# A change to a kernel

A Trainium2 kernel in raw Bass. Each change is traced through the code before it is run; then its result is given, and at the end why.

## The inputs

From the reference program:

~~~python
D_MODEL = 1024
BATCH = 1
SEQ = 512
DEPTH = 1
SSM_WIDTH = 512
SSM_GROUP = 16
SSM_GROUPS = SSM_WIDTH // SSM_GROUP
SSM_STATE = 64
DT_MIN = 0.001
DT_MAX = 0.1
N_HEADS = 8
N_KV_HEADS = 2
HEAD_DIM = 64
Q_PER_KV = N_HEADS // N_KV_HEADS
ATTN_WIDTH = N_HEADS * HEAD_DIM
KV_WIDTH = N_KV_HEADS * HEAD_DIM
WINDOW = 128
BLOCK = 128
SPLITS = (SSM_WIDTH,
          SSM_WIDTH + ATTN_WIDTH,
          SSM_WIDTH + ATTN_WIDTH + KV_WIDTH,
          SSM_WIDTH + ATTN_WIDTH + 2 * KV_WIDTH,
          SSM_WIDTH + ATTN_WIDTH + 2 * KV_WIDTH + D_MODEL)
IN_COLS = SSM_WIDTH + ATTN_WIDTH + 2 * KV_WIDTH + 2 * D_MODEL
N_GROUPS = 4
EXPERTS_PER_GROUP = 4
N_EXPERTS = N_GROUPS * EXPERTS_PER_GROUP
TOP_K = 2
D_EXPERT = 256
EPS = 1e-6
NEG = -1e30
kernel_name = "hybrid_s5_swa_sink_hmoe"
~~~

The reference program's inputs, by name, type and shape:

~~~text
x: float32 [1, 512, 1024]
norm_mix: float32 [1, 1024]
w_in: float32 [1, 1024, 3328]
ssm_lam_re: float32 [1, 32, 64]
ssm_lam_im: float32 [1, 32, 64]
ssm_log_dt: float32 [1, 32]
ssm_b_re: float32 [1, 32, 64, 16]
ssm_b_im: float32 [1, 32, 64, 16]
ssm_c_re: float32 [1, 32, 16, 64]
ssm_c_im: float32 [1, 32, 16, 64]
ssm_d: float32 [1, 512]
w_ssm_glu_val: float32 [1, 512, 1024]
w_ssm_glu_gate: float32 [1, 512, 1024]
q_norm: float32 [1, 64]
k_norm: float32 [1, 64]
attn_sinks: float32 [1, 8]
w_attn_up: float32 [1, 512, 1024]
w_out: float32 [1, 1024, 1024]
norm_ffn: float32 [1, 1024]
w_coarse: float32 [1, 1024, 4]
w_fine: float32 [1, 1024, 16]
w_expert_up: float32 [1, 16, 1024, 512]
w_expert_down: float32 [1, 16, 256, 1024]
~~~

## The kernel

This version passes the check below. Parts that the changes do not touch are left out, as marked.

~~~python
import math
from contextlib import ExitStack
import concourse.bass as bass
from concourse import mybir
F32 = mybir.dt.float32
F32R = mybir.dt.float32r
I32 = mybir.dt.int32
U32 = mybir.dt.uint32
ALU = mybir.AluOpType
ACT = mybir.ActivationFunctionType
AX_X = mybir.AxisListType.X
P = 128
EPS = 1e-6
MAGIC = 1.5 * 2.0 ** 23
TWO_PI_HIGH = 6.28125
TWO_PI_LOW = 2.0 * math.pi - TWO_PI_HIGH
HIDE = 1e30
GELU_IN = math.sqrt(2.0 / math.pi)
GELU_CUBE = 0.044715
def hybrid_layer(nc, x, norm_mix, w_in, lam_re, lam_im, log_dt, b_re, b_im, c_re, c_im, d_skip,
                 w_glu_val, w_glu_gate, q_norm, k_norm, sinks, w_attn_up, w_out, norm_ffn,
                 w_coarse, w_fine, w_up, w_down, out):
    SEQ, D = x.shape[1], x.shape[2]
    DC = D // P
    TT = SEQ // P
    SSM_W = d_skip.shape[1]
    CT_ = SSM_W // P
    GROUPS, STATE = lam_re.shape[1], lam_re.shape[2]
    GCH = b_re.shape[3]
    ST = GROUPS * STATE // P
    SPC = ST // CT_
    SUB = 4
    CH = SEQ // SUB
    TCH = 2 * GCH
    HEADS, HD = sinks.shape[1], q_norm.shape[1]
    KVH = 2
    QPK = HEADS // KVH
    AW = HEADS * HD
    KW = KVH * HD
    NG = w_coarse.shape[2]
    NE = w_fine.shape[2]
    EPG = NE // NG
    DE = w_down.shape[2]
    UP_N = 2 * DE
    CAP = P
    MORE = SEQ // CAP - 1
    LISTS = [0, 2, NE // 2, NE]
    NQ = TT * KVH
    assert CH == P and TCH * SUB == P and SPC * TCH == P and HD * 2 == P and UP_N == 512
    h2_rows = nc.dram_tensor("h2_rows", [SEQ, D], F32, kind="Internal").ap()
    out_rows = out[0]
    with ExitStack() as ctx:
        def sb(name, shape, dt=F32):
            return ctx.enter_context(nc.sbuf_tensor(name, shape, dt))
        def sem(name):
            return ctx.enter_context(nc.semaphore(name))
        SLOT = DC * 512
        DOWN = 2 * D
        SSM_FLOATS = 2 * 512 + 2 * 512 + 2 * SPC * (SUB + 1) * TCH + 512 + 2 * 512 + 2 * 512 + 2 * 512 + 6 * 512
        PIECE = DC * 256
# ... lines 61 to 70 left out
        def part(name, start, size, /, **dims):
            o = at[name] + start
            v = arenas[0][:, o:o + size] if name in front else arenas[1][:, o - n_front:o - n_front + size]
            if dims:
                v = v.rearrange("row (%s) -> row %s" % (" ".join(dims), " ".join(dims)),
                                **{k: d for k, d in list(dims.items())[1:]})
            return v
        def rounded(name, where, start, shape):
            return nc.alloc_sbuf_tensor_at(name, shape, F32R, offset=arena_at + 4 * (at[where] + start))
# ... lines 80 to 88 left out
        m_high = rounded("m_high", "gs", 0, [P, DC, SEQ])
        m_low = rounded("m_low", "ga", 0, [P, DC, SEQ])
        down = [part("ssm", s * DOWN, DOWN, k=2, n=D) for s in range(4)]
        up_high = [rounded(f"up_high{s}", "gs", s * SLOT, [P, SLOT]) for s in range(2)]
# ... lines 93 to 110 left out
        def R(i):
            return part("att", i * P, P)[0:ST, :]
# ... lines 113 to 118 left out
        def spart(name, start=0, size=None, /, **dims):
            return part("ssm", ssm[name][0] + start, size or ssm[name][1], **dims)
        Bre, Bim = (spart(n, s=ST, c=TCH) for n in ("Bre", "Bim"))
        Cre, Cim = (spart(n, s=ST, c=TCH) for n in ("Cre", "Cim"))
        NCL = SPC * (SUB + 1) * TCH
# ... lines 124 to 139 left out
        act_e = [part("ssm", 4 * DOWN + 1024 + 256 * i, 256) for i in range(2)]
        pick = [rounded(f"pick{i}", "rot", 512 * i, [P, TT, CAP])[:] for i in range(2)]
        ident = sb("ident", [P, P])
        before = sb("before", [P, P])
# ... lines 144 to 187 left out
        def bank(name):
            return ctx.enter_context(nc.psum_tensor(name, [P, 512], F32))
        pj = [bank("pj0"), bank("pj1")]
        tp = [bank("tp0"), bank("tp1")]
        sc = [bank("sc0"), bank("sc1")]
# ... lines 193 to 228 left out
        mg_full, mg_act, mg_free, merged_done = (sem(n) for n in ("mg_full", "mg_act", "mg_free", "merged_done"))
        x2_done = sem("x2_done")
        n2_done, h2_scaled, h2T_done, lg_full = (sem(n) for n in ("n2_done", "h2_scaled", "h2T_done", "lg_full"))
        h2_stored = [sem(f"h2_stored{t}") for t in range(TT)]
# ... lines 233 to 239 left out
        up_high_done, up_low_done = sem("up_high_done"), sem("up_low_done")
# ... lines 241 to 267 left out
        def uses(order, key):
            n = order.index(key)
            return n, n % 2, n // 2
# ... lines 271 to 275 left out
        NP = len(pieces)
        P_U, P_QKV, P_G, P_M, P_OUT = 0, 2, 5, 5 + DC, 5 + 2 * DC
        NOUT = NP - P_OUT
        SPLITS = {0: P_QKV + 2, TT + 1: P_G}
        on_pool = [n for n in range(NP) if n == 0 or P_G < n < P_M]
        on_dve = [n for n in range(NP) if n not in on_pool]
        def split_place(n):
            if P_QKV < n < P_G:
                return 4 + n - P_QKV - 1
            return n % 2 if n < P_OUT + 2 else 2 + n % 2
        ring = [part(name, o, SLOT) for name, o in (places[split_place(P_OUT + e)] for e in range(4))]
        up_low = [rounded(f"up_low{e}", *places[split_place(P_OUT + e)], [P, SLOT]) for e in range(4)]
        def piece_size(n):
            return 3 * 512 if pieces[n][0] == "merge" else PIECE
        def piece_used(eng, n):
            if n < P_QKV:
                eng.wait_ge(pj_full, pj_order.index(("u", 2 * n + 1)) + 1)
            elif n < P_G:
                eng.wait_ge(pj_full, pj_order.index(("qkv", TT - 1 if n == P_QKV else 2 * TT - 1)) + 1)
            elif n < P_M:
                eng.wait_ge(pj_full, pj_order.index(("gate", 2 * (n - P_G) + 1)) + 1)
            elif n < P_OUT:
                eng.wait_ge(mg_full, 3 * (n - P_M + 1))
            else:
                eng.wait_ge(pj_full, n_pj + NOUT * (TT - 1) + (n - P_OUT) // 2 * 2 + 2)
        def low_ready(eng, n):
            if n in on_pool:
                eng.wait_ge(low_done_p, on_pool.index(n) + 1)
            else:
                eng.wait_ge(low_done_v, on_dve.index(n) + 1)
        def piece_loads(n):
            return sum(16 * (3 if pieces[j][0] == "merge" else 1) for j in range(n % 2, n + 1, 2))
        def split_high(n):
            nc.scalar.wait_ge(raw_loaded[n % 2], piece_loads(n))
            if n >= P_OUT + 2:
                piece_used(nc.scalar, P_OUT - 1)
            elif P_QKV < n < P_G:
                nc.scalar.wait_ge(tp_full, tp_order.index(("ct", 1)) + 1)
            elif n >= 2:
                piece_used(nc.scalar, n - 4 if P_G <= n < P_G + 2 else n - 2)
            z = piece_size(n)
            nc.scalar.activation(w_high[split_place(n)][:, 0:z], raw[n % 2][:, 0:z], ACT.Copy).then_inc(high_done, 1)
        def split_low(eng, n):
            eng.wait_ge(high_done, n + 1)
            z = piece_size(n)
            s = split_place(n)
            eng.tensor_tensor(w_low[s][:, 0:z], raw[n % 2][:, 0:z], w_high[s][:, 0:z].bitcast(F32), ALU.subtract
                              ).then_inc(low_done_p if n in on_pool else low_done_v, 1)
        def half(h):
            return slice(h * SLOT // 2, (h + 1) * SLOT // 2)
        def piece_w(n, /, **dims):
            z = piece_size(n)
            pat = "p (%s) -> p %s" % (" ".join(dims), " ".join(dims))
            return [w[split_place(n)][:, 0:z].rearrange(pat, **dims) for w in (w_high, w_low)]
        def zy_parts(dst):
            early = slice(0, SEQ - P)
            return [(dst[:, 0:CT_ - 1, :], zT[:, 0:CT_ - 1, :]), (dst[:, CT_:, early], qT[:, :, early]),
                    (dst[:, CT_:, SEQ - P:], qT[:, :, SEQ - P:]), (dst[:, CT_ - 1, :], zT[:, CT_ - 1, :])]
        def merge_banks(m):
            return [pj[0], sc[0], mb[0]] if m % 2 == 0 else [pj[1], sc[1], mb[1]]
        def merge_tmp(m):
            return part("att", (m % 2) * 1536, 1536, f=3, t=SEQ)
        def bc(v, shape):
            return v.broadcast_to(shape)
# ... lines 340 to 421 left out
        def _(g):
            n_pool = [0]
            def link(ins):
                n_pool[0] += 1
                ins.then_inc(pool_chain, 1)
                g.wait_ge(pool_chain, n_pool[0])
# ... lines 428 to 434 left out
            def inverse_root(dst, src, width, ready, n, done):
                g.wait_ge(ready, n)
                g.tensor_tensor(dst, src, half_col[:, 0:width], ALU.pow).then_inc(done, 1)
# ... lines 438 to 443 left out
            g.iota(slot_no[:], pattern=[[1, CAP]], base=0, channel_multiplier=0,
                   allow_small_or_imprecise_dtypes=True).then_inc(const_ready, 1)
            g.iota(tok_id[:], pattern=[[P, TT]], base=0, channel_multiplier=1,
                   allow_small_or_imprecise_dtypes=True).then_inc(const_ready, 1)
            g.iota(e_no[:], pattern=[[1, NE]], base=0, channel_multiplier=0,
                   allow_small_or_imprecise_dtypes=True).then_inc(const_ready, 1)
            g.iota(e_rev[:], pattern=[[-1, NE]], base=NE, channel_multiplier=0,
                   allow_small_or_imprecise_dtypes=True).then_inc(const_ready, 1)
            link(g.iota(dist_raw, pattern=[[1, 2 * P]], base=-P, channel_multiplier=-1,
                        allow_small_or_imprecise_dtypes=True))
            link(g.affine_select(out=dist_raw, in_=dist_raw, compare_op=ALU.is_ge, fill=-HIDE, base=P,
                                 pattern=[[-1, 2 * P]], channel_multiplier=1))
# ... lines 456 to 489 left out
            for j in range(2 * TT):
                H = KVH if j < TT else HEADS
# ... lines 492 to 499 left out
            def gather(e):
                if e >= 2:
                    g.wait_ge(xt_full, 2 * (e - 1))
                g.indirect_dma_start(xg[e % 2], None, h2_rows,
                                     bass.IndirectOffsetOnAxis(idx_all[:, e:e + 1], 0)).then_inc(gathered[e % 2], 16)
            def add_rows(e):
                g.wait_ge(y_scaled, 2 * (e + 1))
                if e:
                    g.wait_ge(y_added, 16 * e)
                g.indirect_dma_start(out_rows, bass.IndirectOffsetOnAxis(idx_all[:, e:e + 1], 0), y_out[e % 2], None,
                                     compute_op=ALU.add).then_inc(y_added, 16)
            for t in range(TT):
                g.wait_ge(h2_stored[t], 16)
            for e in range(NE):
                if e == 5:
                    g.wait_ge(x2_stored, 16 * TT)
                if e >= 5:
                    add_rows(e - 5)
                if e in LISTS:
                    g.wait_ge(idx_done, LISTS.index(e) + 1)
                gather(e)
            for e in range(NE - 5, NE):
# ... lines 522 to 536 left out
        def _(act):
# ... lines 538 to 562 left out
            for c in range(CT_):
                n, b, _ = uses(pj_order, ("u", c))
                act.wait_ge(pj_full, n + 1)
                act.activation(uT[:, c].rearrange("p j n -> p n j"), pj[b][:].rearrange("p (n j) -> p n j", j=SUB),
                               ACT.Copy).then_inc(pj_free[b], 1)
                act.wait_ge(pj_free[b], uses(pj_order, ("u", c))[2] + 1)
# ... lines 569 to 572 left out
            for j in range(2 * TT):
                n, b, _ = uses(pj_order, ("qkv", j))
                W = KW if j < TT else AW
                act.wait_ge(pj_full, n + 1)
                if j >= 2:
                    act.wait_ge(qk_norm, j - 1)
                act.activation(qk_sq[j % 2][:, 0:W // HD, :], pj[b][:, 0:W], ACT.Square).then_inc(qk_evac, 1)
                if j < TT:
                    act.activation(v_tok[:, j, :], pj[b][:, KW:2 * KW], ACT.Copy).then_inc(v_done, 1)
                act.activation(qk_raw[j % 2][:, 0:W // HD, :], pj[b][:, 0:W], ACT.Copy).then_inc(pj_free[b], 1)
                if j in SPLITS:
                    split_high(SPLITS[j])
            for h in range(HEADS):
                act.activation(slope_eye[:, h, :], ident[:], ACT.Copy, scale=2.0 ** (-8.0 * (h + 1) / HEADS)).then_inc(slopes_done, 1)
            def high_zy(n, ready, count):
                act.wait_ge(ready, count)
                dst, src = zy_parts(h_high)[n]
                act.activation(dst, src, ACT.Copy).then_inc(zy_high, 1)
            for i in range(2 * DC + 1):
                if i < 2 * DC:
                    n, b, used = uses(pj_order, ("gate", i))
                    act.wait_ge(pj_full, n + 1)
                    dst = ts_gate[:, i, :] if i < DC else ta_gate[:, i - DC, :]
                    act.activation(dst, pj[b][:], ACT.Tanh, scale=0.5).then_inc(pj_free[b], 1)
                    if i % 2 == 0:
                        split_high(P_G + 1 + i // 2)
# ... lines 599 to 625 left out
                if i % 2 == 0 and i >= 2:
# ... lines 627 to 630 left out
                    act.activation(qT[:, 2 * kv:2 * kv + 2, blk * P:(blk + 1) * P],
                                   pj[b][:, 0:2 * P].rearrange("p (h q) -> p h q", h=2), ACT.Copy).then_inc(pj_free[b], 1)
                    act.wait_ge(pj_free[b], uses(pj_order, ("av", a))[2] + 1)
                    act.sem_inc(av_done, 1)
                    if a == NQ - 1:
                        high_zy(2, av_done, NQ)
                if i % 2 == 0 and i < 2 * DC:
                    a = i // 2
                    W = 2 * P if a >= KVH else P
# ... lines 640 to 647 left out
                if i % 2 == 0 and i < 2 * DC:
                    a = i // 2
                    W = 2 * P if a >= KVH else P
# ... lines 651 to 677 left out
            def merged_high(m):
                act.wait_ge(merged_done, m + 1)
                act.activation(m_high[:, m, :], merge_tmp(m)[:, 1, :], ACT.Copy).then_inc(m_high_done, 1)
# ... lines 681 to 691 left out
            for t in range(TT):
                act.wait_ge(x2_done, NOUT * (t + 1))
                act.activation(part("att", t % 2 * D, D), x2[:, t, :], ACT.Square, accum_out=ssq[:, TT + t:TT + t + 1]).then_inc(sq_done, 1)
                if t >= 2:
# ... lines 696 to 702 left out
            def high_up(e4, e, rnd, h):
                if h == 0:
                    act.wait_ge(ring_loaded[e4], rnd * 16 + 16)
                    if not (isinstance(e, int) and e < 2):
                        act.wait_ge(up_full, e - 1)
                act.activation(up_high[e4 % 2][:, half(h)], ring[e4][:, half(h)], ACT.Copy).then_inc(up_high_done, 1)
            def high_rows(e4, e):
                for f in range(2):
                    act.wait_ge(xt_full, e * 2 + (f + 1))
                    act.activation(xt_high[e4 % 2][:, 4 * f:4 * f + 4, :], tp[f][:].rearrange("p (k n) -> p k n", k=4),
                                   ACT.Copy).then_inc(xt_high_done, 1)
            def turned_act(e4, e):
                act.wait_ge(at_full, e + 1)
                act.activation(actT[e4 % 2], sc[1][:, 0:2 * P].rearrange("p (k n) -> p k n", k=2), ACT.Copy).then_inc(at_done, 1)
            def rows_out(e4, e):
                b = e4 % 2
                if not (isinstance(e, int) and e < 2):
                    act.wait_ge(y_added, e * 16 - 16)
                act.wait_ge(dn_full, e + 1)
                for h in range(2):
                    act.activation(y_out[b][:, h * 512:(h + 1) * 512], mb[h][:], ACT.Copy,
                                   scale=gate_all[:, bass.ds(e, 1)]).then_inc(y_scaled, 1)
            def step(r, e, rnd, before=True, two_before=True, last=False):
                n4, nrnd = (r + 1) % 4, (rnd if r < 3 else rnd + 1)
                if not last:
                    high_up(n4, e + 1, nrnd, 0)
                if two_before:
                    rows_out((r + 2) % 4, e - 2)
                if not last:
                    high_up(n4, e + 1, nrnd, 1)
                if before:
                    turned_act((r + 3) % 4, e - 1)
                act.wait_ge(up_full, e + 1)
                act.activation(th_e[r % 2], pj[r % 2][:, 0:DE], ACT.Tanh, scale=0.5).then_inc(th_done, 1)
                if not last:
                    high_rows(n4, e + 1)
# ... lines 739 to 757 left out
            with act.If(over > 0):
                act.wait_ge(y_added, 16 * NE)
                with act.Fori(0, MORE) as j:
                    with act.Fori(0, NE) as e:
                        act.wait_ge(o_up, j * NE + e + 1)
                        act.activation(th_e[0], pj[0][:, 0:DE], ACT.Tanh, scale=0.5).then_inc(o_th, 1)
                        act.wait_ge(o_at, j * NE + e + 1)
                        act.activation(actT[0], sc[1][:, 0:2 * P].rearrange("p (k n) -> p k n", k=2), ACT.Copy).then_inc(o_atd, 1)
# ... lines 766 to 771 left out
        def _(v):
            n_dve = [0]
            def mark(ins):
                n_dve[0] += 1
                ins.then_inc(dve_chain, 1)
            def settle():
                v.wait_ge(dve_chain, n_dve[0])
            def link(ins):
                mark(ins)
                settle()
            tt, ts, stt = v.tensor_tensor, v.tensor_scalar, v.scalar_tensor_tensor
            def scale_tile(t):
                v.wait_ge(rstd_done, t + 1)
                stt(xn[:, t, :], x_in[:, t, :], rstd[:, t:t + 1], mix_gain, ALU.mult, ALU.mult).then_inc(xn_done, 1)
            def norm2(t):
                if t == 0:
                    v.wait_ge(ffn_gain_loaded, 16)
                    for n in range(NP - 2, NP):
                        low_ready(v, n)
                if t >= 2:
                    v.wait_ge(h2_scaled, t - 1)
                    v.wait_ge(tp_full, n_tp + 2 * (t - 1))
                v.wait_ge(x2_done, NOUT * (t + 1))
                tt(xg[t % 2], x2[:, t, :], ffn_gain, ALU.mult).then_inc(n2_done, 1)
                v.wait_ge(sq_done, TT + t + 1)
                mean_var(ssq[:, TT + t:TT + t + 1], D)
            def norm2_turned(t):
                if t >= 2:
                    v.wait_ge(lg_full, t - 1)
                for f in range(2):
                    v.wait_ge(tp_full, n_tp + 2 * t + f + 1)
                    v.tensor_copy(xgT[t % 2][:, 4 * f:4 * f + 4, :], tp[f][:].rearrange("p (k n) -> p k n", k=4)
                                  ).then_inc(h2T_done, 1)
            def mean_var(dst, n):
                ts(dst, dst, 1.0 / n, EPS, ALU.mult, ALU.add).then_inc(var_done, 1)
# ... lines 807 to 819 left out
            def turned_low(n):
                t, f = n // 2, n % 2
                _, b, _ = uses(tp_order, ("h", t, f))
                v.wait_ge(h_high_done, n + 1)
                hs = (slice(None), slice(4 * f, 4 * f + 4), slice(t * P, (t + 1) * P))
                tt(h_low[hs], tp[b][:].rearrange("p (k n) -> p k n", k=4), h_high[hs].bitcast(F32), ALU.subtract
                   ).then_inc(tp_free[b], 1)
# ... lines 827 to 877 left out
            def cmul(dst, a, b_, tmp):
                mark(tt(tmp(0), a[0], b_[0], ALU.mult))
                mark(tt(tmp(1), a[1], b_[1], ALU.mult))
                mark(tt(tmp(2), a[0], b_[1], ALU.mult))
                mark(tt(tmp(3), a[1], b_[0], ALU.mult))
                settle()
                mark(tt(dst[0], tmp(0), tmp(1), ALU.subtract))
                mark(tt(dst[1], tmp(2), tmp(3), ALU.add))
                settle()
# ... lines 887 to 924 left out
            def qk_variance(j):
                H = KVH if j < TT else HEADS
                v.wait_ge(qk_evac, j + 1)
                link(v.tensor_reduce(qss[:, j, 0:H], qk_sq[j % 2][:, 0:H, :], AX_X, ALU.add))
                ts(qss[:, j, 0:H], qss[:, j, 0:H], 1.0 / HD, EPS, ALU.mult, ALU.add).then_inc(qk_var, 1)
# ... lines 930 to 942 left out
            def qk_turned(j):
                n, b, used = uses(tp_order, ("qkt", j))
                v.wait_ge(tp_full, n + 1)
                t = j % TT
                nh = KVH if j < TT else HEADS // 2
                src = tp[b][:, 0:nh * P].rearrange("p (h n) -> p h n", h=nh)
                if j < TT:
                    v.tensor_copy(kT[:, :, t * P:(t + 1) * P], src).then_inc(tp_free[b], 1)
                else:
                    ts(qT[:, :, t * P:(t + 1) * P], src, qg[:, 2:3], None, ALU.mult).then_inc(tp_free[b], 1)
                v.wait_ge(tp_free[b], used + 1)
                v.sem_inc(qT_done, 1)
            def input_weights(c):
                s0 = slice(c * SPC, (c + 1) * SPC)
                if c:
                    v.wait_ge(tp_full, uses(tp_order, ("w", c - 1, 1))[0] + 1)
                br, bi = Bre[:, s0], Bim[:, s0]
                mark(v.tensor_copy(w1[:, 0, :, SUB - 1, :], br))
                mark(v.tensor_copy(w1[:, 1, :, SUB - 1, :], bi))
                J = SUB - 1
                a, b_ = (bc(pw_down[:, f, :, s0].rearrange("p j (s o) -> p s j o", o=1), [P, SPC, J, TCH]) for f in range(2))
                cmul((w1[:, 0, :, 0:J, :], w1[:, 1, :, 0:J, :]), (steps(br, J), steps(bi, J)), (a, b_), lambda k: lt(k, J))
                v.sem_inc(w1_done, 1)
            def steps(w, n):
                return bc(w.rearrange("p s (o c) -> p s o c", o=1), [P, SPC, n, TCH])
            def lt(k, n):
                m = tb[k + 1] if k < 3 else weight_tmp
                return m.rearrange("p s (j c) -> p s j c", j=SUB)[:, :, 0:n, :]
# ... lines 971 to 989 left out
            def score_max(a):
                blk, kv = a // KVH, a % KVH
                W = 2 * P if blk else P
# ... lines 993 to 1002 left out
            def softmax_sum(a):
                st = lambda i: smx[:, a % 2, i, :]
                v.wait_ge(exp_done, (QPK + 1) * (a + 1))
                link(tt(st(4), st(4), st(3), ALU.add))
                v.reciprocal(st(5), st(4)).then_inc(sum_ready, 1)
            def scan_tile(c):
# ... lines 1009 to 1012 left out
                X, Y = (mb[i][:].rearrange("p (q n) -> p q n", q=SPC) for i in range(2))
# ... lines 1014 to 1027 left out
                L = slice(0, CH - 1)
# ... lines 1029 to 1042 left out
            def low_zy(n):
                v.wait_ge(zy_high, n + 1)
                dst, src = zy_parts(h_low)[n]
                tt(dst, src, zy_parts(h_high)[n][0].bitcast(F32), ALU.subtract).then_inc(zy_low, 1)
# ... lines 1047 to 1096 left out
            def merged_low(m):
                v.wait_ge(m_high_done, m + 1)
                mark(tt(m_low[:, m, :], merge_tmp(m)[:, 1, :], m_high[:, m, :].bitcast(F32), ALU.subtract))
                settle()
                v.sem_inc(m_low_done, 1)
            v.wait_ge(gates_done, 2 * DC)
            for m in range(DC):
                G, V, A = merge_banks(m)
# ... lines 1105 to 1118 left out
            for t in range(TT):
                if t:
                    norm2(t - 1)
                for p_ in range(NOUT):
                    n = NOUT * t + p_
                    if t == 0 and p_ + 1 < NOUT:
                        split_low(v, P_OUT + p_ + 1)
                    xs = x2[:, t, p_ * 256:(p_ + 1) * 256]
                    if t == 0:
                        v.wait_ge(pj_full, n_pj + n + 1)
                        got = pj[n % 2][:, 0:256]
                    else:
                        v.wait_ge(pj_full, n_pj + NOUT * t + p_ // 2 * 2 + 2)
                        got = pj[p_ // 2][:, (1 - p_ % 2) * 256:(2 - p_ % 2) * 256]
                    stt(xs, got, 0.5, xs, ALU.mult, ALU.add).then_inc(x2_done, 1)
                    if t and p_ == NOUT // 2 - 1:
                        norm2_turned(t - 1)
            norm2(TT - 1)
# ... lines 1137 to 1150 left out
            def first_max(dst, src, top, n):
                link(tt(r(11, n), src, bc(col(top), [P, TT, n]), ALU.is_equal))
                link(tt(r(11, n), r(11, n), rev(n), ALU.mult))
                link(v.tensor_reduce(s_(15), r(11, n), AX_X, ALU.max))
                link(tt(dst, r(11, n), bc(col(15), [P, TT, n]), ALU.is_equal))
# ... lines 1156 to 1199 left out
            def fill_lists(k):
                lo, hi = LISTS[k], LISTS[k + 1]
                for e in range(lo, hi):
                    if e >= 2:
                        v.wait_ge(idx_full, e - 1)
                    tt(pick[e % 2], bc(slot_no[:].rearrange("p (o n) -> p o n", o=1), [P, TT, CAP]),
                       bc(pos[:, e, :].rearrange("p (t o) -> p t o", o=1), [P, TT, CAP]), ALU.is_equal).then_inc(pick_done, 1)
                v.wait_ge(idx_full, hi)
                c0 = 128 + 64 * (k // 2)
                got = sc[k % 2][:, c0:c0 + 4 * (hi - lo)].rearrange("p (e n) -> p e n", n=4)
                v.tensor_copy(idx_all[:, lo:hi], got[:, :, 0])
                v.tensor_reduce(gate_all[:, lo:hi], got[:, :, 1:3], AX_X, ALU.add).then_inc(idx_done, 1)
# ... lines 1212 to 1216 left out
            def low_rows(e4, e):
                for f in range(2):
                    v.wait_ge(xt_high_done, e * 2 + (f + 1))
                    fs = (slice(None), slice(4 * f, 4 * f + 4), slice(None))
                    tt(xt_low[e4 % 2][fs], tp[f][:].rearrange("p (k n) -> p k n", k=4), xt_high[e4 % 2][fs].bitcast(F32),
                       ALU.subtract).then_inc(xt_done, 1)
            def low_up(e4, e, h):
                v.wait_ge(up_high_done, e * 2 + (h + 1))
                tt(up_low[e4][:, half(h)], ring[e4][:, half(h)], up_high[e4 % 2][:, half(h)].bitcast(F32), ALU.subtract
                   ).then_inc(up_low_done, 1)
            def swiglu(e4, e):
                b = e4 % 2
                v.wait_ge(th_done, e + 1)
                stt(a1_e[b], th_e[b], 1.0, pj[b][:, 0:DE], ALU.add, ALU.mult).then_inc(act_done, 1)
                v.wait_ge(act_done, e * 2 + 1)
                stt(act_e[b], a1_e[b], 0.5, pj[b][:, DE:UP_N], ALU.mult, ALU.mult).then_inc(act_done, 1)
            def step(r, e, last=False):
                n4 = (r + 1) % 4
                if not last:
                    low_up(n4, e + 1, 0)
                    low_up(n4, e + 1, 1)
                    low_rows(n4, e + 1)
                swiglu(r, e)
# ... lines 1240 to 1253 left out
            with v.If(over > 0):
                v.wait_ge(y_added, 16 * NE)
                with v.Fori(0, MORE) as j:
# ... lines 1257 to 1259 left out
                    with v.Fori(0, NE) as e:
                        tt(pick[0], bc(slot_no[:].rearrange("p (o n) -> p o n", o=1), [P, TT, CAP]),
                           bc(pos[:, bass.ds(e, 1), :].rearrange("p e (t o) -> p (e t) o", o=1), [P, TT, CAP]),
                           ALU.is_equal).then_inc(o_pick, 1)
# ... lines 1264 to 1270 left out
                        v.wait_ge(o_th, j * NE + e + 1)
                        stt(a1_e[0], th_e[0], 1.0, pj[0][:, 0:DE], ALU.add, ALU.mult).then_inc(o_act, 1)
                        v.wait_ge(o_act, (j * NE + e) * 2 + 1)
                        stt(act_e[0], a1_e[0], 0.5, pj[0][:, DE:UP_N], ALU.mult, ALU.mult).then_inc(o_act, 1)
                        v.wait_ge(o_st, (j * NE + e + 1) * 16)
        @block.tensor
        def _(pe):
            def fill(order, frees, key):
                n, b, used = uses(order, key)
                if used:
                    pe.wait_ge(frees[b], used)
                return b
            pe.wait_ge(const_ready, 3)
            for t in range(TT):
                pe.wait_ge(xn_done, t + 1)
                for f in range(2):
# ... lines 1287 to 1289 left out
                    ins.then_inc(tp_full, 1)
            def product(dst, terms, first=True, last=True):
                for i, ((sh, sl), (mh, ml)) in enumerate(terms):
                    pe.matmul(dst, sh, mh, start=first and i == 0, stop=False)
                    pe.matmul(dst, sh, ml, start=False, stop=False)
                    ins = pe.matmul(dst, sl, mh, start=False, stop=last and i == len(terms) - 1)
                return ins
            def piece_ready(n):
                pe.wait_ge(high_done, n + 1)
                low_ready(pe, n)
# ... lines 1300 to 1303 left out
            for c in range(CT_):
# ... lines 1305 to 1308 left out
                c0 = c % 2 * P
                product(pj[b][:], [(both(w, k, slice(c0, c0 + P)), both(h_hl, k, slice(None))) for k in range(DC)]
                        ).then_inc(pj_full, 1)
                if c == 0:
# ... lines 1313 to 1322 left out
                            ins = pe.transpose(tp[b][:, g * P:(g + 1) * P], c_exp[:, f, g].rearrange("p g s -> p (g s)"), ident[:])
                        ins.then_inc(tp_full, 1)
            def turn_qk(j):
                pe.wait_ge(qk_norm, j + 1)
                b = fill(tp_order, tp_free, ("qkt", j))
                for k in range(KVH if j < TT else HEADS // 2):
                    ins = pe.transpose(tp[b][:, k * P:(k + 1) * P],
                                       qk_nrm[j % 2][:, 2 * k:2 * k + 2, :].rearrange("p h d -> p (h d)"), ident[:])
                ins.then_inc(tp_full, 1)
            for j in range(2 * TT):
                b = fill(pj_order, pj_free, ("qkv", j))
                tok = slice(j % TT * P, (j % TT + 1) * P)
                if j < TT:
                    if j == 0:
                        piece_ready(P_QKV)
                    dst, w, at_k = pj[b][:, 0:256], piece_w(P_QKV, k=DC, n=256), lambda w, k: both(w, k, slice(None))
                else:
                    if j == TT:
                        piece_ready(P_QKV + 1)
                        piece_ready(P_QKV + 2)
                    dst = pj[b][:].rearrange("p (s n) -> p s n", s=2)
                    w = [q_split[:, :, f].rearrange("p s (k n) -> p s k n", k=DC) for f in range(2)]
                    at_k = lambda w, k: both(w, slice(None), k, slice(None))
                product(dst, [(both(h_hl, k, tok), at_k(w, k)) for k in range(DC)]).then_inc(pj_full, 1)
                if j >= 2:
                    turn_qk(j - 2)
            def scores(a):
                blk, kv = a // KVH, a % KVH
                W = 2 * P if blk else P
                t0 = blk * P
                pe.wait_ge(qT_done, 2 * TT)
                pe.wait_ge(const_ready, 10)
                pe.wait_ge(slopes_done, HEADS)
                if a:
                    pe.wait_ge(exp_done, (QPK + 1) * a)
                for h in range(QPK):
                    hh = kv * QPK + h
                    ps = slice((hh % 2) * HD, (hh % 2) * HD + HD)
                    dst = sc[h % 2][:, (h // 2) * 2 * P:(h // 2) * 2 * P + W]
                    pe.matmul(dst, slope_eye[:, hh, :], neg_dist[:, 2 * P - W:], start=True, stop=False)
                    ins = pe.matmul(dst, qT[ps, hh // 2, t0:t0 + P], kT[ps, kv, t0 + P - W:t0 + P], start=False, stop=True)
                ins.then_inc(sc_full, 1)
            def turn_probs(a):
                blk = a // KVH
                pe.wait_ge(p_done, QPK * (a + 1))
                for f in range(2 if blk else 1):
                    b = fill(tp_order, tp_free, ("pt", a, f))
                    for h in range(QPK):
                        ins = pe.transpose(tp[b][:, h * P:(h + 1) * P], probs[a % 2][:, h, f * P:(f + 1) * P], ident[:])
                    ins.then_inc(tp_full, 1)
            n_pt = [0]
            def values(a):
                blk, kv = a // KVH, a % KVH
                nf = 2 if blk else 1
                n_pt[0] += nf
                pe.wait_ge(pT_done, n_pt[0])
                pe.wait_ge(v_done, TT)
                b = fill(pj_order, pj_free, ("av", a))
                ph = pT.rearrange("p f (a b) q -> p f b a q", b=2)
                for odd in range(2):
                    for f in range(nf):
                        ins = pe.matmul(pj[b][odd * HD:(odd + 1) * HD, 0:2 * P].rearrange("p (a q) -> p a q", a=2),
                                        v_tok[:, blk - nf + 1 + f, kv * HD:(kv + 1) * HD], ph[:, f, odd],
                                        start=f == 0, stop=f == nf - 1)
                ins.then_inc(pj_full, 1)
            def turn_input_weights(c):
                pe.wait_ge(w1_done, c + 1)
                for f in range(2):
                    b = fill(tp_order, tp_free, ("w", c, f))
                    for q in range(SPC):
                        ins = pe.transpose(tp[b][:, q * P:(q + 1) * P], w1[:, f, q].rearrange("p i c -> p (i c)"), ident[:])
                    ins.then_inc(tp_full, 1)
            def own_inputs(c):
                pe.wait_ge(cl_done, c + 1)
                b = fill(tp_order, tp_free, ("k", c))
                for q in range(SPC):
                    s = c * SPC + q
                    dst = tp[b][0:TCH, q * P:(q + 1) * P]
                    pe.matmul(dst, Bre[:, s, :], CLre[:, q, 0:SUB, :], start=True, stop=False)
                    ins = pe.matmul(dst, Bim[:, s, :], CLim[:, q, 0:SUB, :], start=False, stop=True)
                ins.then_inc(tp_full, 1)
            def chunk_inputs(c):
                pe.wait_ge(w1T_done, 2 * (c + 1))
                pe.wait_ge(u4_loaded, 16 * SUB * SPC)
                if c:
                    pe.wait_ge(yv_done, c)
                    pe.wait_ge(y_evac, c)
                for q in range(SPC):
                    for f in range(2):
                        ins = pe.matmul(mb[f][:, q * P:(q + 1) * P], w1T[:, f, q, :], u4[:, c * SPC + q, :], start=True, stop=True)
                ins.then_inc(bu_full, 1)
            def chunk_outputs(c):
                pe.wait_ge(S_done, c + 1)
                pe.wait_ge(toep_done, SUB * (c + 1))
                yb = mb[0][:].rearrange("p (j c) -> p j c", j=SUB)
                for q in range(SPC):
                    dst = yb[:, :, q * TCH:(q + 1) * TCH]
                    pe.matmul(dst, u4[:, c * SPC + q, :], toep[:, q, :], start=q == 0, stop=False, skip_group_check=True)
                for q in range(SPC):
                    dst = yb[:, :, q * TCH:(q + 1) * TCH]
                    pe.matmul(dst, Sre[:, q, :], CLre[:, q, 1:, :], start=False, stop=False, skip_group_check=True)
                    ins = pe.matmul(dst, Sim[:, q, :], CLim[:, q, 1:, :], start=False, stop=q == SPC - 1, skip_group_check=True)
                ins.then_inc(y_full, 1)
            def turn_outputs(c):
                pe.wait_ge(y_evac, c + 1)
                yt = tb[0].rearrange("p q n -> p (q n)")
                for j in range(SUB):
                    ins = pe.transpose(mb[1][:, j * P:(j + 1) * P], yt[:, j * P:(j + 1) * P], ident[:])
                ins.then_inc(z_full, 1)
            for i in range(2 * DC + 1):
                if i < 2 * DC:
                    if i % 2 == 0:
                        piece_ready(P_G + i // 2)
                    w = piece_w(P_G + i // 2, k=DC, n=256)
                    b = fill(pj_order, pj_free, ("gate", i))
                    c0 = i % 2 * P
                    product(pj[b][:], [(both(w, k, slice(c0, c0 + P)), both(h_hl, k, slice(None))) for k in range(DC)]
                            ).then_inc(pj_full, 1)
                if i == 0:
                    for j in range(2 * TT - 2, 2 * TT):
                        turn_qk(j)
                if i % 4 == 0 and i >= 4:
                    turn_outputs(i // 4 - 1)
                if i % 4 == 0 and i < 2 * DC:
                    turn_input_weights(i // 4)
                if i % 4 == 1:
                    chunk_inputs(i // 4)
                if i % 4 == 2:
                    own_inputs(i // 4)
                if i % 2 == 0 and i < 2 * DC:
                    scores(i // 2)
                if i % 2 == 1:
                    if i % 4 == 3:
                        chunk_outputs(i // 4)
                    turn_probs(i // 2)
                if i % 2 == 0 and i >= 2:
                    values(i // 2 - 1)
            pe.wait_ge(gates_done, 2 * DC)
            pe.wait_ge(exp_done, (QPK + 1) * NQ)
            for m in range(DC):
                if m >= 2:
                    pe.wait_ge(mg_free, m - 1)
                piece_ready(P_M + m)
                w = piece_w(P_M + m, f=3, k=4, n=P)
                G, V, A = merge_banks(m)
                early = CT_ - 1 if m == 0 else 0
                if early:
                    pe.wait_ge(zy_low, 1)
                    for f, dst in ((0, G), (1, V)):
                        product(dst[:], [(both(w, f, k, slice(None)), both(h_hl, k, slice(None))) for k in range(early)], last=False)
                for f, dst, k0, done in ((2, A, CT_, 0), (0, G, 0, early), (1, V, 0, early)):
                    if m == 0:
                        pe.wait_ge(zy_low, 3 if f == 2 else 4)
                    product(dst[:], [(both(w, f, k, slice(None)), both(h_hl, k0 + k, slice(None))) for k in range(done, 4)],
                            first=not done).then_inc(mg_full, 1)
            m_hl = (m_high, m_low)
            def turn_norm2(t):
                pe.wait_ge(n2_done, t + 1)
                if t:
                    pe.wait_ge(h2T_done, 2 * t)
                else:
                    for b in range(2):
                        pe.wait_ge(tp_free[b], (n_tp + 1 - b) // 2)
                for f in range(2):
                    for k in range(4):
                        ins = pe.transpose(tp[f][:, k * P:(k + 1) * P], xg[t % 2][:, (4 * f + k) * P:(4 * f + k + 1) * P], ident[:])
                    ins.then_inc(tp_full, 1)
            def router(t):
                pe.wait_ge(h2T_done, 2 * (t + 1))
                for k in range(DC):
                    ins = pe.matmul(sc[0][:, t * (NG + NE):(t + 1) * (NG + NE)], xgT[t % 2][:, k, :], rw[:, k, :],
                                    start=k == 0, stop=k == DC - 1)
                ins.then_inc(lg_full, 1)
            for t in range(TT):
                for p_ in range(NOUT):
                    if t == 0:
                        piece_ready(P_OUT + p_)
                    w = piece_w(P_OUT + p_, k=DC, n=256)
                    n = NOUT * t + p_
                    tok = slice(t * P, (t + 1) * P)
                    if t == 0:
                        if n >= 2:
                            pe.wait_ge(x2_done, n - 1)
                        for k in range(DC):
                            if n == 0:
                                pe.wait_ge(m_low_done, k + 1)
                            ins = product(pj[n % 2][:, 0:256], [(both(m_hl, k, tok), both(w, k, slice(None)))],
                                          k == 0, k == DC - 1)
                        ins.then_inc(pj_full, 1)
                    elif p_ % 2 == 0:
                        pe.wait_ge(x2_done, n - 1 if n == NOUT else n - 2)
                        w2 = [x[:, p_ // 2].rearrange("p s (k n) -> p s k n", k=DC) for x in (out_high, out_low)]
                        product(pj[p_ // 2][:].rearrange("p (s n) -> p s n", s=2),
                                [(both(m_hl, k, tok), both(w2, slice(None), k, slice(None))) for k in range(DC)]).then_inc(pj_full, 2)
                    if t and p_ == NOUT // 2 - 1:
                        turn_norm2(t - 1)
                    if t and p_ == NOUT - 1:
                        router(t - 1)
            turn_norm2(TT - 1)
            router(TT - 1)
            pe.wait_ge(r_pe, 1)
            pe.wait_ge(const_ready, 10)
            flat = lambda i: rt[:, i].rearrange("p t e -> p (t e)")
            pe.matmul(sc[0][:, 0:TT * NE], before[:], flat(6), start=True, stop=False)
            pe.matmul(sc[0][:, 0:TT * NE], ones[:], flat(7), start=False, stop=True).then_inc(lg_full, 1)
            pe.matmul(mb[0][:, 0:NE], ones[:], cnt[:], start=True, stop=True).then_inc(lg_full, 1)
            pe.wait_ge(route_done, 1)
            def place_lists(lo, hi):
                for e in range(lo, hi):
                    place_list(e)
            def place_list(e):
                k = sum(e >= lo for lo in LISTS[1:])
                c0 = 128 + 64 * (k // 2) + 4 * (e - LISTS[k])
                pe.wait_ge(pick_done, e + 1)
                for t in range(TT):
                    ins = pe.matmul(sc[k % 2][:, c0:c0 + 4], pick[e % 2][:, t, :], tg[:, e, t, :], start=t == 0, stop=t == TT - 1)
                ins.then_inc(idx_full, 1)
            def turn_rows(e4, e, n_rows):
                pe.wait_ge(gathered[e4 % 2], n_rows)
                for f in range(2):
                    if not (isinstance(e, int) and e == 0):
                        pe.wait_ge(xt_done, e * 2 + (f - 1))
                    for k in range(4):
                        ins = pe.transpose(tp[f][:, k * P:(k + 1) * P], xg[e4 % 2][:, (4 * f + k) * P:(4 * f + k + 1) * P], ident[:])
                    ins.then_inc(xt_full, 1)
            def up(e4, e):
                pe.wait_ge(xt_done, (e + 1) * 2)
                if not (isinstance(e, int) and e < 2):
                    pe.wait_ge(act_done, e * 2 - 2)
                w = [x[:].rearrange("p (k n) -> p k n", k=DC) for x in (up_high[e4 % 2], up_low[e4])]
                for h in range(2):
                    pe.wait_ge(up_low_done, e * 2 + (h + 1))
                    for k in range(h * DC // 2, (h + 1) * DC // 2):
                        xs, ws = both((xt_high[e4 % 2], xt_low[e4 % 2]), k), both(w, k)
                        pe.matmul(pj[e4 % 2][:], xs[0], ws[0], start=k == 0, stop=False)
                        pe.matmul(pj[e4 % 2][:], xs[0], ws[1], start=False, stop=False)
                        ins = pe.matmul(pj[e4 % 2][:], xs[1], ws[0], start=False, stop=k == DC - 1)
                ins.then_inc(up_full, 1)
            def turn_act(n4, e):
                e4 = (n4 + 3) % 4
                pe.wait_ge(act_done, (e + 1) * 2)
                if not (isinstance(e, int) and e == 0):
                    pe.wait_ge(at_done, e)
                for k in range(2):
                    ins = pe.transpose(sc[1][:, k * P:(k + 1) * P], act_e[e4 % 2][:, k * P:(k + 1) * P], ident[:])
                ins.then_inc(at_full, 1)
            def down_(e4, e, rnd):
                pe.wait_ge(at_done, e + 1)
                pe.wait_ge(down_loaded[e4], rnd * 16 + 16)
                if not (isinstance(e, int) and e == 0):
                    pe.wait_ge(y_scaled, e * 2)
                for h in range(2):
                    for k in range(2):
                        ins = pe.matmul(mb[h][:], actT[e4 % 2][:, k, :], down[e4][:, k, h * 512:(h + 1) * 512], start=k == 0, stop=k == 1)
                ins.then_inc(dn_full, 1)
            def step(e4, e, rnd, first=False, lists=False, last=False):
                up(e4, e)
                if lists:
                    pe.wait_ge(idx_done, 2)
                    place_lists(LISTS[2], NE)
                if not first:
                    turn_act(e4, e - 1)
                if not last:
                    n4 = (e4 + 1) % 4
                    turn_rows(n4, e + 1, (rnd if e4 < 3 else rnd + 1) * 32 + (16 * (n4 // 2) + 16))
                if not first:
                    p4 = (e4 + 3) % 4
                    down_(p4, e - 1, rnd if e4 else rnd - 1)
            place_lists(0, LISTS[2])
            turn_rows(0, 0, 16)
            for e in range(4):
                step(e, e, 0, first=e == 0, lists=e == 3)
            with pe.Fori(0, NE // 4 - 2) as i:
                for r in range(4):
                    step(r, i * 4 + (r + 4), i + 1)
            for e in range(NE - 4, NE):
                step(e % 4, e, e // 4, last=e == NE - 1)
            turn_act(0, NE - 1)
            down_(3, NE - 1, NE // 4 - 1)
            pe.wait_ge(dn_full, NE)
            pe.sem_inc(o_dn, 1)
            pe.wait_ge(flag_done, 1)
            over = pe.value_load(flag[0:1, 0:1], min_val=0, max_val=1)
            with pe.If(over > 0):
                w = ring[0].rearrange("p (k n) -> p k n", k=DC)
                with pe.Fori(0, MORE) as j:
                    with pe.Fori(0, NE) as e:
                        b = j * NE + e
                        pe.wait_ge(o_pick, b + 1)
                        for t in range(TT):
                            ins = pe.matmul(sc[0][:, 128:132], pick[0][:, t, :],
                                            tg[:, bass.ds(e, 1), t, :].rearrange("p e n -> p (e n)"), start=t == 0, stop=t == TT - 1)
                        ins.then_inc(o_idxf, 1)
                        pe.wait_ge(o_gath, (b + 1) * 16)
                        for k in range(DC):
                            ins = pe.transpose(tp[k // 4][:, (k % 4) * P:(k % 4 + 1) * P], xg[0][:, k * P:(k + 1) * P], ident[:])
                        ins.then_inc(o_xt, 1)
                        pe.wait_ge(o_xtd, (b + 1) * 2)
                        pe.wait_ge(o_w, (b + 1) * 32)
                        for k in range(DC):
                            ins = pe.matmul(pj[0][:], xgT[0][:, k, :], w[:, k, :], start=k == 0, stop=k == DC - 1)
                        ins.then_inc(o_up, 1)
                        pe.wait_ge(o_act, (b + 1) * 2)
                        for k in range(2):
                            ins = pe.transpose(sc[1][:, k * P:(k + 1) * P], act_e[0][:, k * P:(k + 1) * P], ident[:])
                        ins.then_inc(o_at, 1)
                        pe.wait_ge(o_atd, b + 1)
                        for h in range(2):
                            for k in range(2):
                                ins = pe.matmul(mb[h][:], actT[0][:, k, :], down[0][:, k, h * 512:(h + 1) * 512], start=k == 0, stop=k == 1)
                        ins.then_inc(o_dn, 1)
_INS = ['x', 'norm_mix', 'w_in', 'ssm_lam_re', 'ssm_lam_im', 'ssm_log_dt', 'ssm_b_re', 'ssm_b_im', 'ssm_c_re',
        'ssm_c_im', 'ssm_d', 'w_ssm_glu_val', 'w_ssm_glu_gate', 'q_norm', 'k_norm', 'attn_sinks', 'w_attn_up',
        'w_out', 'norm_ffn', 'w_coarse', 'w_fine', 'w_expert_up', 'w_expert_down']
_OUTS = [((1, 512, 1024), 'float32')]
def kernel(**inputs):
    import numpy as _np
    import concourse.bacc as _bacc
    from concourse import mybir as _mybir
    from concourse.bass_utils import run_bass_kernel_spmd as _run
    nc = _bacc.Bacc("TRN2", target_bir_lowering=False, num_devices=1)
    arrays, args = {}, []
    for name in _INS:
        a = _np.ascontiguousarray(inputs[name])
        arrays[f"in_{name}_dram"] = a
        args.append(nc.dram_tensor(f"in_{name}_dram", a.shape, _mybir.dt.from_np(a.dtype), kind="ExternalInput").ap())
    for i, (shape, dtype) in enumerate(_OUTS):
        dt = _mybir.dt.from_np(_np.dtype(dtype))
        args.append(nc.dram_tensor(f"out_{i}_dram", shape, dt, kind="ExternalOutput").ap())
    hybrid_layer(nc, *args)
    r = _run(nc, [arrays], core_ids=[0])
    got = tuple(r.results[0][f"out_{i}_dram"] for i in range(len(_OUTS)))
    return got[0]
~~~

## The check

Each version is built for the chip and then run in the instruction-level simulator with its race detector on. The run must end, and the outputs must be finite and agree with the reference within bounds. A version can fail by a data race, a semaphore race, a deadlock, NaN or inf, wrong values, a read of memory that it has not written, or a refusal by the build. The simulator fills memory that was never written with NaN and refuses most reads of bytes that still belong to an earlier tile.

## Change 1, to the kernel above

~~~diff
--- before.py
+++ after.py
@@ -1520,16 +1520,24 @@
                         router(t - 1)
             turn_norm2(TT - 1)
             router(TT - 1)
+            def keep_busy(n, held):
+                for _ in range(n):
+                    pe.matmul(pj[1][:], held[:, 0:P], held, start=True, stop=True)
+            pe.wait_ge(x2_done, NOUT * TT)
+            keep_busy(14, m_low[:, 0, :])
             pe.wait_ge(r_pe, 1)
             pe.wait_ge(const_ready, 10)
             flat = lambda i: rt[:, i].rearrange("p t e -> p (t e)")
             pe.matmul(sc[0][:, 0:TT * NE], before[:], flat(6), start=True, stop=False)
             pe.matmul(sc[0][:, 0:TT * NE], ones[:], flat(7), start=False, stop=True).then_inc(lg_full, 1)
             pe.matmul(mb[0][:, 0:NE], ones[:], cnt[:], start=True, stop=True).then_inc(lg_full, 1)
+            keep_busy(9, m_low[:, 0, :])
             pe.wait_ge(route_done, 1)
             def place_lists(lo, hi):
                 for e in range(lo, hi):
                     place_list(e)
+                    if e < LISTS[2]:
+                        keep_busy(2, m_low[:, 0, :])
             def place_list(e):
                 k = sum(e >= lo for lo in LISTS[1:])
                 c0 = 128 + 64 * (k // 2) + 4 * (e - LISTS[k])
@@ -1590,6 +1598,7 @@
                     down_(p4, e - 1, rnd if e4 else rnd - 1)
             place_lists(0, LISTS[2])
             turn_rows(0, 0, 16)
+            keep_busy(9, pick[1].rearrange("p t n -> p (t n)"))
             for e in range(4):
                 step(e, e, 0, first=e == 0, lists=e == 3)
             with pe.Fori(0, NE // 4 - 2) as i:
~~~

### Trace

1. Hunk by hunk.
- `keep_busy(n, held)` is new: it writes the whole bank `pj[1]` and increments nothing.
- A wait on `x2_done` for `NOUT * TT`, then 14 matmuls on `m_low[:, 0, :]`.
- Nine more on `m_low`, before `route_done`.
- Two more on `m_low` after each list with `e < LISTS[2]`.
- Nine on `pick[1]`, after `turn_rows(0, 0, 16)` and before `step(0, ...)`.

2. Operands. `m_low` is F32R `[P, DC, SEQ]`, so `m_low[:, 0, :]` is `[128, 512]` and `held[:, 0:P]` is `[128, 128]`. The product is 128 x 512 fp32, 2 KiB per partition: one bank. `pick[i]` ends in `[:]`, hence is an AP; `p t n -> p (t n)` merges 4 x 128 into 512. Both operands are F32R, as in `product`. Legal.

3. Can the added wait block? NOUT = 4 (`ring` has one slot per output piece and P_OUT + 4 = NP fits the four `x2` slices of 256), TT = 4, so the target is 16. `turn_norm2(3)` already waits `n2_done` 4, and `norm2(3)` increments that only after `x2_done` 16. The wait is already met. It adds no cycle.

4. Is `pj[1]` free? Its last reader before the change is `stt(xs, got, ...)` at t=3, p_=3, which takes `x2_done` to 16. The wait covers that VectorE read, so there is no bank collision. The next user is `up(1, 1)`, on the same engine, whose first matmul has start true: it clears the bits and overwrites. The Trainium skill's PSUM page states that matmuls start and complete in program order. `up(0, 0)` uses `pj[0]`. Readers of `pj[1]` wait `up_full` 2, after every filler.

5. Could a filler run while `pj[1]` holds expert data? `place_lists(LISTS[2], NE)` runs in `step(3, ...)` after `up(3, 3)`, when `pj[1]` holds expert 3. NE = 16, LISTS = [0, 2, 8, 16], so e runs 8..15 and `if e < LISTS[2]` is false each time. For e = 0..7 no expert product exists yet. Closed.

6. Who writes `m_low` first? `merged_low` does, and `pe.wait_ge(m_low_done, k + 1)` reached 8 in the first output product. Initialised and finite.

7. Who overwrites `m_low` later? `up_high1` starts at `gs` + 4096 floats, and `m_high` occupies 8 x 512 = 4096 from `gs`. If `ga` follows `gs`, `up_high[1]` is `m_low`. Can ScalarE's `high_up(1, 1, ...)` run during the fillers? For e=1 it waits only for `ring_loaded`, not `up_full`, so its place in ScalarE's program decides. It belongs to ScalarE `step(0, 0, ...)`, which then waits `up_full` 1. `up(0, 0)` needs `xt_done` 2, which needs `xt_high_done` 2, from `high_rows(0, 0)`. That call must therefore precede ScalarE's `step(0)`, or the original would stop. It waits `xt_full` 1 and 2, issued by `turn_rows(0, 0, 16)` after every `m_low` filler. The overwrite is ordered.

8. Other possible occupants of `ga`. `up_high[0]` starts at `gs` and spans just 4096 floats. `norm2(0)` writes `xg` and `norm2_turned(0)` writes `xgT` while t=1 products still read `m_low`, so the passing layout must keep those apart from it. `down` is in `ssm`, `pick` in `rot`. The `places` table and router scratch placement are left out. The output weights held at the `places` slots coexist with `m_low`; the exact span of each slot is not printed.

9. `pick[1]` reads. The last write before them is for e=7, and `place_list(7)` waited `pick_done` 8: written. The next writer is e=9 in `fill_lists(2)`, which waits only `idx_full` 8, incremented before these fillers. Is that a write-after-read race?

10. VectorE's order decides. The same `fill_lists(2)` call at e=10 waits `idx_full` 9, from `place_list(8)`, which TensorE reaches only after `up(3, 3)`. That product waits `act_done` 2*3-2 = 4, so VectorE's `swiglu(0, 0)` and `swiglu(1, 1)` must come before the call; otherwise the original deadlocks. `swiglu(0, 0)` waits `th_done` 1, whose ScalarE instruction waits `up_full` 1, whose matmul follows the nine fillers and completes after them. So the e=9 write is ordered. The overflow path writes `pick[0]`, much later.

11. Neighbours. The `sc[0]` and `mb[0]` products keep their own increments, and `pj[1]` is a different bank. No threshold changes, since the fillers increment nothing; results of `pj[1]` are never consumed.

12. Weighing. No failure follows from the printed lines. The riskiest access is `pick[1]` against the e=9 write, closed by `act_done` 4 through `th_done` and `up_full`; next is `m_low` against `up_high[1]`, closed by `xt_full` 2. The remaining doubt is the unprinted arena layout. The forecast is a pass.

Verdict before the run: it passes the check (chance of passing: 88 in 100).

### Result

The version passed the check. It also gave the right result on a Trainium2 chip.

## Why change 1 passed

A near version failed with a data race:

~~~text
RaceCondition: Single-core race (core 0)
WRITE(up_high1_56) without proper synchronization with prior op READ(m_low_54) which is PE instruction #1734, but this WRITE is only synchronized with PE instructions through #1725.
Prior Instruction I-5164 :  PE Matmult out=[dt.float32@pj1_set:[[512, 128], [1, 512]]] in=[dt.float32r@m_low_54_set+512:[[4096, 128], [1, 512]], dt.float32r@m_low_54_set:[[4096, 128], [1, 128]]] start_tensor_calc=True stop_tensor_calc=True tile_size=(128, 128) tile_position=(0, 0) 
[cut]
~~~

From that version to this one:

~~~diff
--- before.py
+++ after.py
@@ -1521,9 +1521,9 @@
             turn_norm2(TT - 1)
             router(TT - 1)
-            def keep_busy(n):
+            def keep_busy(n, held):
                 for _ in range(n):
-                    pe.matmul(pj[1][:], m_low[:, 0, 0:P], m_low[:, 1, :], start=True, stop=True)
+                    pe.matmul(pj[1][:], held[:, 0:P], held, start=True, stop=True)
             pe.wait_ge(x2_done, NOUT * TT)
-            keep_busy(14)
+            keep_busy(14, m_low[:, 0, :])
             pe.wait_ge(r_pe, 1)
             pe.wait_ge(const_ready, 10)
@@ -1532,5 +1532,5 @@
             pe.matmul(sc[0][:, 0:TT * NE], ones[:], flat(7), start=False, stop=True).then_inc(lg_full, 1)
             pe.matmul(mb[0][:, 0:NE], ones[:], cnt[:], start=True, stop=True).then_inc(lg_full, 1)
-            keep_busy(9)
+            keep_busy(9, m_low[:, 0, :])
             pe.wait_ge(route_done, 1)
             def place_lists(lo, hi):
@@ -1538,5 +1538,5 @@
                     place_list(e)
                     if e < LISTS[2]:
-                        keep_busy(2)
+                        keep_busy(2, m_low[:, 0, :])
             def place_list(e):
                 k = sum(e >= lo for lo in LISTS[1:])
@@ -1599,5 +1599,5 @@
             place_lists(0, LISTS[2])
             turn_rows(0, 0, 16)
-            keep_busy(9)
+            keep_busy(9, pick[1].rearrange("p t n -> p (t n)"))
             for e in range(4):
                 step(e, e, 0, first=e == 0, lists=e == 3)
~~~

The easy place to break is the last `keep_busy(9, ...)`, placed after `turn_rows(0, 0, 16)`. `up_high1` starts 4096 floats into `gs`, and the message's race between WRITE(up_high1_56) and READ(m_low_54) confirms that it overlaps `m_low`. ScalarE's `high_up(1, 1, ...)` waits `ring_loaded` but skips `up_full`, because `e < 2`. The TensorE order it already has likely comes from `high_rows(0, 0)`, which waits `xt_full` 2, the last transpose of `turn_rows`.

The near version read `m_low` in the nine fillers after that increment. The message fits: the write is ordered through PE #1725, the read is #1734, exactly nine later. So #1725 is likely the last transpose and #1734 the ninth filler. The rule, from the code and the message, is that an increment orders only what precedes it; the fillers increment nothing.

This version reads `pick[1]` there. The fillers that still read `m_low` all precede those transposes, and the Trainium skill says matmuls complete in program order. The next write of `pick[1]`, for e = 9, follows `swiglu(0, 0)`: the e = 10 wait in the same call needs `up(3, 3)`, which needs `act_done` 4. `swiglu(0, 0)` needs `th_done` 1, hence `up_full` 1, which follows the fillers.

The trace in hindsight. The forecast was right. Steps 7, 9 and 10 decided it, for the real reasons: `m_low` reads end before `xt_full` 2, and the `pick[1]` rewrite waits behind `up_full` 1. Step 7 inferred the ScalarE prologue order and the `gs`/`ga` adjacency from left-out lines. The near version's message settles the overlap, and its sync through #1725 fits the order. Step 10 inferred the VectorE call order by excluding a deadlock, which is sound because `fill_lists(2)` is one contiguous call. Step 8's doubt about other occupants of the arena is settled for the simulator by the pass; the right chip result alone would not exclude a race.

To carry over. When filler matmuls without an increment are added, check for each placement which later write of the operand's bytes, under any aliased name, is ordered by an increment after the filler; an increment issued just before it does not protect it.
